# A change to a kernel

A Trainium2 kernel in raw Bass. Each change is traced through the code before it is run; then its result is given, and at the end why.

## The inputs

From the reference program:

~~~python
D_MODEL = 1024
BATCH = 1
SEQ = 1024
DEPTH = 1
DEC_BATCH = 8
DEC_SEQ = 1
PAST_LEN = 8192
PAGE_SIZE = 128
D_CONV = D_MODEL // 2
CONV_W = 31
D_GMLP = D_MODEL // 2
GMLP_HEADS = 8
GMLP_HEAD_DIM = D_GMLP // GMLP_HEADS
CHUNK = 128
IN_W = 2 * D_CONV + 2 * D_GMLP + 2 * D_MODEL
PEER_HEADS = 8
N_KEYS = 128
N_EXPERTS = N_KEYS * N_KEYS
D_KEY = 256
TOPK = 16
PEER_BLOCK = 128
EPS = 1e-6
kernel_name = "hybrid_conv_gmlp_peer_adaln_step"
_drawn_inputs = setup_inputs
def setup_inputs(seed: int = 0) -> dict:
    key = jax.random.key(seed)
    ks = jax.random.split(key, 32)
    def nrm(k, shape, scale):
        return scale * jax.random.normal(k, shape, jnp.float32)
    L = DEPTH
    return {
        "x_prompt": nrm(ks[0], (BATCH, SEQ, D_MODEL), 1.0),
        "x_sample": nrm(ks[1], (DEC_BATCH, DEC_SEQ, D_MODEL), 1.0),
        "state_conv": nrm(ks[2], (DEPTH, DEC_BATCH, CONV_W - 1, D_CONV), 0.5),
        "c_prompt": nrm(ks[3], (BATCH, D_MODEL), 1.0),
        "c_sample": nrm(ks[4], (DEC_BATCH, D_MODEL), 1.0),
        "w_ada": nrm(ks[5], (L, D_MODEL, 6 * D_MODEL), 0.5 * D_MODEL ** -0.5),
        "b_ada": nrm(ks[6], (L, 6 * D_MODEL), 0.02),
        "g_mix": 1.0 + nrm(ks[7], (L, D_MODEL), 0.05),
        "w_in": nrm(ks[8], (L, D_MODEL, IN_W), D_MODEL ** -0.5),
        "w_dw": nrm(ks[9], (L, CONV_W, D_CONV), CONV_W ** -0.5),
        "b_dw": nrm(ks[10], (L, D_CONV), 0.02),
        "g_cn": 1.0 + nrm(ks[11], (L, D_CONV), 0.05),
        "b_cn": nrm(ks[12], (L, D_CONV), 0.02),
        "w_conv_out": nrm(ks[13], (L, D_CONV, D_MODEL), D_CONV ** -0.5),
        "g_v": 1.0 + nrm(ks[14], (L, D_GMLP), 0.05),
        "b_v": nrm(ks[15], (L, D_GMLP), 0.02),
        "w_s": nrm(ks[16], (L, GMLP_HEADS, CHUNK, CHUNK), CHUNK ** -0.5),
        "b_s": 1.0 + nrm(ks[17], (L, GMLP_HEADS, CHUNK), 0.1),
        "w_gmlp_out": nrm(ks[18], (L, D_GMLP, D_MODEL), D_GMLP ** -0.5),
        "w_out": nrm(ks[19], (L, D_MODEL, D_MODEL), D_MODEL ** -0.5),
        "g_ffn": 1.0 + nrm(ks[20], (L, D_MODEL), 0.05),
        "w_q": nrm(ks[21], (L, D_MODEL, PEER_HEADS * D_KEY), D_MODEL ** -0.5),
        "k1": nrm(ks[22], (L, N_KEYS, D_KEY // 2), (D_KEY // 2) ** -0.5),
        "k2": nrm(ks[23], (L, N_KEYS, D_KEY // 2), (D_KEY // 2) ** -0.5),
        "u_tab": nrm(ks[24], (L, N_EXPERTS, D_MODEL), D_MODEL ** -0.5),
        "v_tab": nrm(ks[25], (L, N_EXPERTS, D_MODEL), (PEER_HEADS * TOPK) ** -0.5),
        "g_final": 1.0 + nrm(ks[26], (D_MODEL,), 0.05),
    }
def setup_inputs(seed=0):
    import zlib
    import numpy as np
    out = dict(_drawn_inputs(seed))
    spreads = {}
    factors = {'b_dw': 8.0,
     'g_cn': 8.0,
     'b_cn': 8.0,
     'b_v': 2.855,
     'b_s': 3.538,
     'g_ffn': 8.0,
     'w_q': 4.125,
     'k1': 4.097,
     'k2': 4.193,
     'u_tab': 4.589,
     'v_tab': 4.108}
    for name, (base, spread) in spreads.items():
        noise = np.random.default_rng([zlib.crc32(name.encode()), seed]).standard_normal(out[name].shape)
        drawn = base * np.exp(spread * noise) if base else spread * noise
        out[name] = __import__('jax').numpy.asarray(drawn.astype(out[name].dtype))
    for name, factor in factors.items():
        out[name] = (out[name] * factor).astype(out[name].dtype)
    return out
~~~

## The kernel

This version passes the check below. Parts that the changes do not touch are left out, as marked.

~~~python
from contextlib import ExitStack
import numpy as np
import concourse.bass as bass
from concourse import mybir
D = 1024
NP = 1024
NS = 8
NT = NP + NS
P = 128
KC = D // P
DC = 512
CC = DC // P
W = 31
NB = NP // P
NBT = NB + 1
H = 8
HD = 64
NCH = 2 * H
TOP = 16
NKEY = 128
EPS = 1e-6
ROWS = [16, 8, 5, 4, 3, 2, 2, 2] + [1] * 8
NC = sum(ROWS)
LOW = -3.0e38
NSLOT = H * TOP
RING = 5
RING_1 = RING + 8
PIECE = 1024
STARTS = [0, 2, 5]
NB1 = STARTS[-1]
NBL = NBT - NB1
SB = NBL - 1
GT = (NBL - 1) * P + NS
NBG = max(b - a for a, b in zip(STARTS, STARTS[1:]))
NBM = max(NBG, NBL)
GX = max(NBG * P, GT)
AW = max(NBG, NBL - 1) * P + W - 1
ROWS_1, ROWS_2 = 8, 10
LAST = len(STARTS)
QUAD = 32
NQ = P // QUAD
PAIRS = NSLOT * P // (2 * P)
HALF = PAIRS // 2
SPAIRS = NS // 2
NPAIRS = NB * PAIRS + SPAIRS
SAMPLE_AT = (NB - 1) * PAIRS
ROUTE_PIECES = 10
NORM_STEP = 2
WIDE_AT = NB1 * PAIRS
PE_BASE, DVE_BASE = 1.6, 3.0
ROUTE_LOADS = [1.6, 1.6, 3.9, 3.6, 5.5, 5.5, 5.5, 8.4, 0.7, 3.5]
class Group:
    def to(self, name, n):
        return self.S[name], self.base.get(name, 0) + n
def totals(g):
    nb, ng = g.nb, g.ng
    out = {}
    for names, n in (("sum_sq xs_ready xT_mm nT_done", 2 * nb), ("mean_sq root", 2),
                     ("gate_mm lin_mm sig_a a_done u_mm u_done", CC * ng), ("sig_y y_done", CC),
                     ("v_mm v_stat v_root v_done sg_mm sg_done t2b_mm n2_done sm_diff sm_exp routes", nb),
                     ("conv", CC * W), ("gb_mm ob_mm sig_b mb_done ga_mm oa_mm sig_g m_done", KC * ng),
                     ("mean_mm sq_act var_mm std_act", ng), ("yc yn_done gt_mm gt_done tables", 1),
                     ("wo_mm x1_done", 4 * nb), ("q_mm", NCH * ng), ("q_done s_mm s_done", NCH)):
        out |= dict.fromkeys(names.split(), n)
    return out
def gap(n):
    for _ in range(n):
        yield
def place(at):
    if SAMPLE_AT <= at < SAMPLE_AT + SPAIRS:
        return None, 0, at - SAMPLE_AT
    at -= SPAIRS if at >= SAMPLE_AT else 0
    return at // PAIRS, at % PAIRS // HALF, at % HALF
def half_start(h):
    return HALF * h + (SPAIRS if h >= 2 * (NB - 1) else 0)
def buffer_plan():
    plan, uses, newest = [], [0] * ROWS_2, [None] * ROWS_2
    for at in range(NPAIRS):
        tiles = []
        for _ in range(2):
            free = range(ROWS_1 if at < WIDE_AT else ROWS_2)
            r = min(free, key=lambda i: -1 if newest[i] is None else newest[i])
            tiles.append((r, uses[r], newest[r]))
            uses[r] += 1
            newest[r] = at
        plan.append(tiles)
    return plan
PLAN = buffer_plan()
def build(nc, t):
    f32, u32 = mybir.dt.float32, mybir.dt.uint32
    ALU, ACT, AX = mybir.AluOpType, mybir.ActivationFunctionType, mybir.AxisListType
    ctx = ExitStack()
    with ctx:
        def sb(name, shape, dt=f32):
            return ctx.enter_context(nc.sbuf_tensor(name, shape, dt))
        def part(area, at, *shape):
            names = "abc"[:len(shape)]
            spec = "p (%s) -> p %s" % (" ".join(names), " ".join(names))
            return area[:, at:at + int(np.prod(shape))].rearrange(spec, **dict(zip(names, shape)))
# ... lines 100 to 103 left out
        squares = part(big, 6 * 2 * D, KC * GX // D, D)
        more_rows = sb("more_rows", [P, (ROWS_1 - 6) * 2 * D]) if ROWS_1 > 6 else None
        tables_at = 2 * NBG * H * NC
        mbuf_size = max(KC * GX, tables_at + NBG * H * TOP + H * NC, NBL * H * TOP + H * NC + 2 * TOP * NC)
# ... lines 108 to 146 left out
        gate = sb("gate", [P, 4, NQ, QUAD])
        gate_n = sb("gate_n", [P, NSLOT])
        sigc = gate[:, 0, :, :].rearrange("p a b -> p (a b)")[:, 0:KC * (1 + NS)].rearrange("p (k n) -> p k n", k=KC)
        wd = sb("wd", [P, 8, QUAD])
        mask = sb("mask", [P, QUAD])
# ... lines 152 to 154 left out
        eye8 = sb("eye8", [P, NS, NS])
# ... lines 156 to 172 left out
        gel = sb("gel", [P, 8])
        idxs = sb("idxs", [P, NS], u32)
        gsT = keys[:, 1, 0:NS]
        sT = keys[:, 0, 0:64].rearrange("p (a b) -> p a b", a=2)
        wmask = keys[:, 0, 64:64 + NS * NS].rearrange("p (a b) -> p a b", a=NS)
        def row(r):
            if r < 6:
                return big[:, r * 2 * D:(r + 1) * 2 * D]
            if r < ROWS_1:
                return more_rows[:, (r - 6) * 2 * D:(r - 5) * 2 * D]
            if r < 8:
                return big[:, (12 + 2 * (r - ROWS_1)) * D:(14 + 2 * (r - ROWS_1)) * D]
            return w1[:, 0:2 * D] if r == 8 else arena[:, 0:2 * D]
        ps = ctx.enter_context(nc.psum_tensor("ps", [P, 8, 512], f32))
        def bank2(b):
            return ps[:, b:b + 2, :].rearrange("p b n -> p (b n)")
        def pair(i):
            return 2 + 2 * (i % 3)
# ... lines 191 to 194 left out
        S = {n: ctx.enter_context(nc.semaphore(n)) for n in group_names}
        S |= {f"{n}{g}": ctx.enter_context(nc.semaphore(f"{n}{g}")) for n in ("x_in", "out_x1") for g in range(1, LAST + 1)}
        for n in """c_in small_in gfin_in consts masked sigmoid_c silu ada_mm ada_row adaT_mm mod_done
# ... lines 198 to 200 left out
            S[n] = ctx.enter_context(nc.semaphore(n))
        s_piece = [ctx.enter_context(nc.semaphore(f"piece{i}")) for i in range(RING_1)]
        s_row = [ctx.enter_context(nc.semaphore(f"rows{i}")) for i in range(ROWS_2)]
        def width(b):
            return P if b < NB else NS
# ... lines 206 to 225 left out
        GROUPS = []
# ... lines 227 to 231 left out
        before = {g.n: GROUPS[g.n - 2] for g in GROUPS[1:]}
        def group_of(b):
            return GROUPS[max(i for i in range(LAST) if STARTS[i] <= b)]
        def cols(b):
            i = b - group_of(b).blocks[0]
            return slice(i * P, i * P + width(b))
        w_in, pieces, first_piece = t["w_in"], [], {}
        ada_piece = []
        def half_pieces(kind, src, i, done, count):
            for rows in range(2):
                pieces.append((kind, src, 2 * i + rows, done, count))
        def ada_pieces(lo, hi):
            for i in range(lo, hi):
                ada_piece.append(len(pieces))
                half_pieces("ada", t["w_ada"], i, S["ada_mm"], i + 1)
# ... lines 247 to 270 left out
        def piece(n):
            k = KC if pieces[n][0] in ("in", "wq") else KC // 2
            return home(n).rearrange("p (k n) -> p k n", k=k)
        def rows_of(n, c):
            return piece(n + c // (KC // 2))[:, c % (KC // 2), :]
# ... lines 276 to 283 left out
        def home(n):
            slot = slot_of[n]
            if slot < RING:
                return wring[:, slot * PIECE:(slot + 1) * PIECE]
            if slot < RING + 4:
                return big[:, (8 + slot - RING) * D:(9 + slot - RING) * D]
            return xr[:, slot - RING - 4, :]
        def norm_loads(g):
            yield from [(0.1, 0.1)] * (g.nb + 7)
            yield from [(1.5, 2.0)] * (2 * g.nb)
# ... lines 294 to 326 left out
        def later_turns(g):
            return [(g, turn) for turn in range(1, g.nb)]
# ... lines 329 to 373 left out
        def x1_again(b):
            return homes[b]
        gfin = homes[NBT]
        finals = list(range(NB - 1)) + [NB, NB - 1]
        SMALL_IN = 16 * (4 + CC + 2 * H + 2)
        block = ctx.enter_context(nc.Block())
        @block.sync
        def _(sp):
# ... lines 382 to 385 left out
            def load(n):
                kind, src, col, _, _ = pieces[n]
                if user_ahead[n] is not None:
                    done, count = pieces[user_ahead[n]][3:]
                    sp.wait_ge(done, count)
                sp.dma_start(home(n), src[col]).then_inc(s_piece[slot_of[n]], 16)
# ... lines 392 to 399 left out
            for h in range(H):
                at = slice(HD * (h % 2), HD * (h % 2) + HD)
                sp.dma_start(bs[at, h // 2, :], t["b_s"][h:h + 1, :].broadcast_to([HD, P])).then_inc(S["small_in"], 16)
                sp.dma_start(w00[at, h // 2:h // 2 + 1], t["w_s00"][h:h + 1, :].broadcast_to([HD, 1])
                             ).then_inc(S["small_in"], 16)
            for i, name in enumerate(("g_v", "b_v")):
                sp.dma_start(rowv[:, i, :], t[name].broadcast_to([P, DC])).then_inc(S["small_in"], 16)
            def spill(g):
                sp.wait_ge(*g.to("x1_done", 4 * g.nb))
                for b in g.blocks:
                    w = width(b)
                    sp.dma_start(t["x1_rows"][b * P:b * P + w, :], g.xn[0:w, b - g.blocks[0], :]).then_inc(g.S["out_x1"], 16)
            def with_spill(n, g):
                load(n)
                if pieces[n][0] == "wq" and pieces[n][2] == 3:
                    spill(g)
            def bring_x(g):
                for b in g.blocks:
                    sp.dma_start(xn1[:, b, :], t["x"][b * P:(b + 1) * P, :]).then_inc(g.S["x_in"], 16)
# ... lines 419 to 451 left out
            sp.wait_ge(S["out_hist"], 16 * (1 + CC))
            sp.wait_ge(*GL.to("routes", GL.nb))
            for g in GROUPS:
                sp.wait_ge(*g.to("out_x1", 16 * g.nb))
            for b in range(NBT):
                w = width(b)
                sp.dma_start(x1_again(b)[0:w, :], t["x1_rows"][b * P:b * P + w, :]).then_inc(S["x1_back"], 16)
            sp.dma_start(gfin, t["g_final"].broadcast_to([P, D])).then_inc(S["gfin_in"], 16)
            for n, b in enumerate(finals):
                w = width(b)
# ... lines 462 to 465 left out
        def _(pe):
            mmul = nc.tensor.matmul
            def arrived(n):
                pe.wait_ge(s_piece[slot_of[n]], 16 * (turn_of[n] + 1))
            def ada_turn(n):
                pe.wait_ge(S["ada_row"], n + 1)
                for j in range(2):
                    at = (2 * n + j) * (1 + NS)
                    mm = mmul(ps[:, 1, at:at + 1 + NS], mod_rows[:, (2 * n + j) * P:(2 * n + j + 1) * P],
                              mask[:, 0:1 + NS], start=True, stop=True)
                mm.then_inc(S["adaT_mm"], 1)
# ... lines 477 to 494 left out
            def front(g):
                s, tg, ng, nb = g.S, g.tg, g.ng, g.nb
                n = first_piece[g.n]
                def tiles(n, col, gi, out, done, src=nT, k=KC):
                    for c in range(k):
                        mm = mmul(out, piece(n)[:, c, col:col + P], src[:, c, gi * tg:(gi + 1) * tg],
                                  start=(c == 0), stop=(c == k - 1))
                        if c == k - 1:
                            mm.then_inc(done, 1)
                        if c % 4 == 3:
                            yield
                def norm(turn):
                    yield from gap(nb + 8)
                    for i, b in enumerate(g.blocks):
                        w = width(b)
                        pe.wait_ge(*g.to("xs_ready", turn * nb + i + 1))
                        if i >= 3:
                            pe.wait_ge(*g.to("nT_done", turn * nb + i - 2))
                        for c in range(KC):
                            mm = nc.tensor.transpose(bank2(pair(i))[:, c * P:c * P + w], xs[0:w, i % 2, c * P:(c + 1) * P],
                                                     ident[0:w, 0:w])
                        mm.then_inc(s["xT_mm"], 1)
                        yield from gap(2)
# ... lines 518 to 660 left out
                for ch in range(NCH + 3):
# ... lines 662 to 669 left out
                    if ch >= 2 and ch - 2 < NCH:
# ... lines 671 to 674 left out
                        for i in range(g.nf):
                            mm = mmul(ps[:, 6 + k % 2, i * P:(i + 1) * P], qbuf[:, k % 2, i * P:(i + 1) * P],
                                      keys[:, k % 2, :], start=True, stop=True)
                        mm.then_inc(s["s_mm"], 1)
                    yield
                yield from gap(4)
                if g.n == LAST:
                    pe.wait_ge(*g.to("q_done", NCH))
                    for ch in range(NCH):
                        mm = mmul(ps[0:NS, 2 + ch // 4, (ch % 4) * P:(ch % 4 + 1) * P], qs[:, ch, :], keys[:, ch % 2, :],
                                  start=True, stop=True)
                    mm.then_inc(S["qs_mm"], 1)
                    pe.wait_ge(*g.to("s_done", NCH))
                    for c in range(KC):
                        mm = nc.tensor.transpose(bank2(6)[0:NS, c * P:(c + 1) * P], mod[:, 5 * KC + c, 1:1 + NS], ident[:])
                    mm.then_inc(s["gt_mm"], 1)
                yield from gap(36)
            for _ in front(G1):
                pass
            def value(at):
                b, half, m = place(at)
                rows = [row(tile[0]) for tile in PLAN[at]]
                pe.wait_ge(S["weights"], at + 1)
                if b is None:
                    if m == 0:
                        pe.wait_ge(S["acc_read"], 2 * (NB - 1) - 1)
                    for k in (2 * m, 2 * m + 1):
                        for h in range(2):
                            mm = mmul(ps[QUAD * h:QUAD * h + NS, 0, :], wmask[:, k, :],
                                      rows[k % 2][:, D + 512 * h:D + 512 * (h + 1)],
                                      start=(k == 0), stop=(k == NS - 1))
                else:
                    if m == 0 and at == half_start(2 * (NB - 1)):
                        pe.wait_ge(S["acc_read"], 2 * (NB - 1) + 1)
                    elif m == 0 and 2 * b + half >= 2:
                        pe.wait_ge(S["acc_read"], 2 * b + half - 1)
                    for h in range(2):
                        for jj in range(2):
                            j = 2 * h + jj
                            mm = mmul(ps[QUAD * j:QUAD * (j + 1), half, :], wd[:, 2 * (at % 4) + jj, :],
                                      rows[jj][:, D + 512 * h:D + 512 * (h + 1)],
                                      start=(m == 0), stop=(m == HALF - 1))
                mm.then_inc(S["rows_used"], 1)
            def sample_x(k):
                if k >= 3:
                    pe.wait_ge(S["dots"], SAMPLE_AT + (k - 3) // 2 + 1)
                for half in range(2):
                    mm = mmul(ps[:, pair(k) + half, :], ident[0:NS, k:k + 1].broadcast_to([NS, P]),
                              xn2[0:NS, SB, 512 * half:512 * (half + 1)], start=True, stop=True)
                mm.then_inc(S["xb_mm"], 1)
            made = [0]
            def begin(at):
                b, _, m = place(at)
                if b is None:
                    while made[0] < min(NS, max(3, 2 * m + 2)):
                        sample_x(made[0])
                        made[0] += 1
            beside_peer(begin, value, {g.n: front(g) for g in GROUPS[1:]}, lambda at: None, share=0.5)
        @block.scalar
        def _(act_):
            ac = nc.scalar.activation
            k_ = [0]
            act_.wait_ge(S["c_in"], 64)
            ac(sigc, cT[:, :, 0:1 + NS], ACT.Sigmoid).then_inc(S["sigmoid_c"], 1)
            def ada_rows(lo, hi):
                for i in range(lo, hi):
                    act_.wait_ge(S["ada_mm"], i + 1)
                    ac(mod_rows[:, i * 256:(i + 1) * 256], ps[:, 7 * (i % 2), 0:256], ACT.Copy
                       ).then_inc(S["ada_row"], 1)
            def replicate(h, c):
                b, half = h // 2, h % 2
                j, q = 2 * half + c // NQ, c % NQ
                if c == 0:
                    g = group_of(b)
                    act_.wait_ge(*g.to("n2_done", b - g.blocks[0] + 1))
                    if h >= 2:
                        act_.wait_ge(S["dots"], half_start(h - 2) + HALF)
                xn = xn1[:, b, :] if b < NB1 else xn2[:, b - NB1, :]
                made = ac(xr[QUAD * q:QUAD * (q + 1), j, :], xn[QUAD * j:QUAD * (j + 1), :], ACT.Copy)
                if c == 7:
                    made.then_inc(S["xr_ready"], 1)
            def front(g):
                s, tg, ng, nb = g.S, g.tg, g.ng, g.nb
                if g.n >= 2:
                    yield from gap(2)
                def norm(turn):
                    for i, b in enumerate(g.blocks):
                        w = width(b)
                        x = (x_first if g.n == LAST and turn == 0 else g.xn)[0:w, i, :]
                        n_sq = KC * GX // D
                        out = squares[0:w, i % n_sq, :]
# ... lines 766 to 770 left out
                        if i >= n_sq:
                            act_.wait_ge(*g.to("sum_sq", turn * nb + i - n_sq + 1))
                        ac(out, x, ACT.Square, accum_out=stat[0:w, 0, b:b + 1]).then_inc(s["sum_sq"], 1)
                        yield
                    yield from gap(2)
                    act_.wait_ge(*g.to("mean_sq", turn + 1))
                    lo, hi = g.blocks[0], g.blocks[-1] + 1
                    ac(stat[:, 1, lo:hi], stat[:, 0, lo:hi], ACT.Sqrt).then_inc(s["root"], 1)
                    if g.n == 1 and turn == 0:
                        ada_rows(0, 8)
# ... lines 781 to 786 left out
                for i in range(CC * ng):
# ... lines 788 to 793 left out
                    k_[0] += 1
                    ac(sig[:, i % 2, 0:tg], ps[:, pair(i), 0:tg], ACT.Tanh, scale=0.5).then_inc(S["act_chain"], 1)
                    act_.wait_ge(S["act_chain"], k_[0])
                    ac(sig[:, i % 2, 0:tg], sig[:, i % 2, 0:tg], ACT.Copy, scale=0.5, bias=0.5).then_inc(s["sig_a"], 1)
                    yield
                yield from gap(5)
                if g.n >= 2:
                    act_.wait_ge(*before[g.n].to("routes", before[g.n].nb))
                for i in range(CC * ng):
                    c, gi = i // ng, i % ng
                    yield
                    act_.wait_ge(*g.to("u_mm", i + 1))
                    ac(uT[:, c, gi * tg:(gi + 1) * tg], ps[:, 2 + i % 6, 0:tg], ACT.Copy).then_inc(s["u_done"], 1)
                    yield
                yield from gap(5)
                for i in range(nb + 2):
                    yield
                    if i >= 2:
                        b = g.blocks[i - 2]
                        w = width(b)
                        act_.wait_ge(*g.to("v_stat", i - 1))
                        ac(vroot[0:w, b:b + 1], mv[0:w, b, 1:2], ACT.Sqrt, bias=eps[0:w, :]).then_inc(s["v_root"], 1)
                    yield from gap(3)
                if g.n == 1:
                    ada_rows(8, 16)
                yield from gap(4 + 2 * nb + 5)
                def gates(gate_sem, sig_sem, done):
                    for i in range(KC * ng):
                        yield from gap(2)
                        act_.wait_ge(*g.to(gate_sem, i + 1))
                        if i >= 2:
                            act_.wait_ge(*g.to(done, i - 1))
                        ac(sig[:, i % 2, 0:tg], ps[:, pair(i), 0:tg], ACT.Tanh, scale=0.5).then_inc(s[sig_sem], 1)
                        yield
                    yield from gap(5)
# ... lines 829 to 835 left out
                for gi in range(ng):
                    at = slice(gi * tg, (gi + 1) * tg)
                    ac(ysq[:, :, at], yT[:, :, at], ACT.Square).then_inc(s["sq_act"], 1)
                    yield
                yield from gap(3)
                act_.wait_ge(*g.to("var_mm", ng))
                for gi in range(ng):
                    ac(rbc[:, gi * tg:(gi + 1) * tg], ps[:, 4 + gi, 0:tg], ACT.Sqrt, bias=eps[:]).then_inc(s["std_act"], 1)
                yield from gap(4)
                act_.wait_ge(*g.to("yn_done", 1))
# ... lines 846 to 857 left out
                elif g.n == LAST:
                    act_.wait_ge(*g.to("v_done", nb))
                    act_.wait_ge(*g.to("sg_done", nb))
                    ac(gts, bank2(6)[0:NS, :], ACT.Copy, scale=0.5)
                ac(g.gt1, bank2(2), ACT.Copy, scale=0.5).then_inc(s["gt_done"], 1)
                yield from gap(2)
                yield from gap(8 * nb + 3)
                yield from norm(1)
                yield from gap(5)
                for i, b in enumerate(g.blocks):
# ... lines 868 to 870 left out
                    if i == 0:
                        act_.wait_ge(*g.to("out_x1", 16 * nb))
                    ac(g.xn[0:w, i, :], bank2(pair(i))[0:w, :], ACT.Copy).then_inc(s["n2_done"], 1)
                    yield
                yield from gap(3)
# ... lines 876 to 892 left out
                if g.n == LAST:
                    act_.wait_ge(*g.to("gt_mm", 2))
                    act_.wait_ge(*g.to("x1_done", 4 * nb))
                    ac(gts, bank2(6)[0:NS, :], ACT.Copy).then_inc(s["gt_done"], 1)
                yield from gap(11 + 8 * ng if g.n == LAST else 11)
                next(g.numerators)
                yield from gap(5)
            def numerators(g):
                for turn, i in enumerate(g.order):
                    act_.wait_ge(*g.to("sm_diff", turn + 1))
                    ac(gate_n[:], gate_n[:], ACT.Exp).then_inc(g.S["sm_exp"], 1)
                    yield
            for g in GROUPS:
                g.numerators = numerators(g)
            for _ in front(G1):
                pass
            def gelu(at):
                c = 2 * (at % 4)
                if at >= 4:
                    act_.wait_ge(S["rows_used"], at - 3)
                act_.wait_ge(S["dots"], at + 1)
                if place(at)[0] is None:
                    last = ac(gel[:, c:c + 2], act[:, c:c + 2], ACT.Gelu)
                else:
                    for jj in range(2):
                        last = ac(wd[:, c + jj, :], mask[:], ACT.Gelu, scale=act[:, c + jj:c + jj + 1])
                last.then_inc(S["gelu"], 1)
            def square(n):
                b = finals[n]
                w = width(b)
                act_.wait_ge(S["x2_done"], n + 1)
                if n >= 2:
                    act_.wait_ge(S["fin_sq"], n - 1)
                ac(part(w2, 0, 2, D)[0:w, n % 2, :], x1_again(b)[0:w, :], ACT.Square, accum_out=stat[0:w, 0, n:n + 1]
                   ).then_inc(S["fin_sq"], 1)
            def root(turn, lo, hi):
                act_.wait_ge(S["fin_ms"], turn)
                ac(stat[:, 1, lo:hi], stat[:, 0, lo:hi], ACT.Sqrt).then_inc(S["fin_root"], 1)
            exps = {route_pieces[first + 6]: g for g, _, first in routing}
            copies = {half_start(h - 1) + 20 + c: (h, c) for h in range(2, 2 * NB) for c in range(8)}
            last_block = half_start(2 * (NB - 1))
            def extra(at):
                if at in exps:
                    next(exps[at].numerators)
                if at in copies:
                    replicate(*copies[at])
                n, rest = divmod(at - last_block - 1, NORM_STEP)
                if rest == 0 and 3 <= n < NB + 3:
                    square(n - 3)
                if rest == 0 and n == NB + 4:
                    root(1, 0, NB)
# ... lines 944 to 947 left out
        def _(pool):
# ... lines 949 to 954 left out
            gp.iota(iota[:], [[1, NC]], base=0, channel_multiplier=0, allow_small_or_imprecise_dtypes=True)
            gp.memset(eye8[:], 0.0).then_inc(S["pool_chain"], 1)
            pool.wait_ge(S["pool_chain"], 1)
            gp.affine_select(out=eye8[:], in_=eye8[:], compare_op=ALU.not_equal, fill=1.0, base=0,
# ... lines 959 to 962 left out
            gp.affine_select(out=wsT, in_=wsT, compare_op=ALU.is_ge, fill=0.0, base=0,
                             pattern=[[0, H], [1, P]], channel_multiplier=-1).then_inc(S["masked"], 1)
            def fetch(r, index):
                gp.indirect_dma_start(row(r), None, t["experts"],
                                      bass.IndirectOffsetOnAxis(ap=index, axis=0)).then_inc(s_row[r], 16)
            for at in range(NPAIRS):
                b, half, m = place(at)
# ... lines 970 to 973 left out
                elif m == 0 and half == 0 and b > 0:
                    g = group_of(b)
                    pool.wait_ge(*g.to("routes", b - g.blocks[0] + 1 if b < NB - 1 else g.nb))
                if at == WIDE_AT:
                    pool.wait_ge(*GL.to("q_mm", NCH * GL.ng))
# ... lines 979 to 981 left out
                for jj in range(2):
                    r, _, earlier = PLAN[at][jj]
                    if earlier is not None:
                        pool.wait_ge(S["rows_used"], earlier + 1)
                    if b is None:
                        fetch(r, idxs[:, 2 * m + jj:2 * m + jj + 1])
# ... lines 988 to 990 left out
        def _(dve):
            v = nc.vector
            k_ = [0]
            def link(ins):
                k_[0] += 1
                ins.then_inc(S["dve_chain"], 1)
                dve.wait_ge(S["dve_chain"], k_[0])
            def rsqrt(lo, hi):
                sq_, root_, out, tmp = (stat[:, i, lo:hi] for i in range(4))
                link(v.reciprocal(out, root_))
                link(v.tensor_tensor(tmp, out, out, ALU.mult))
                link(v.tensor_tensor(tmp, tmp, sq_, ALU.mult))
                link(v.tensor_scalar(tmp, tmp, -0.5, 1.5, ALU.mult, ALU.add))
                link(v.tensor_tensor(out, out, tmp, ALU.mult))
# ... lines 1005 to 1009 left out
            def modulation(lo, hi, turn):
                dve.wait_ge(S["adaT_mm"], hi // 2)
                link(v.tensor_tensor(mod[:, lo:hi, :],
                                     ps[:, 1, lo * (1 + NS):hi * (1 + NS)].rearrange("p (k n) -> p k n", n=1 + NS),
                                     bada[:, lo:hi].unsqueeze(2).broadcast_to([P, hi - lo, 1 + NS]), ALU.add))
                sc, gg, kk = ((scale1, gmix, 1), (scale2, gffn, 4))[turn]
                v.scalar_tensor_tensor(out=sc[:], in0=mod[:, kk * KC:(kk + 1) * KC, :], scalar=1.0,
                                       in1=gg[:].unsqueeze(2).broadcast_to([P, KC, 1 + NS]),
                                       op0=ALU.add, op1=ALU.mult).then_inc(S["mod_done"], 1)
                dve.wait_ge(S["mod_done"], turn + 1)
            def front(g):
# ... lines 1021 to 1026 left out
                    def scaled(i):
                        w = width(g.blocks[i])
                        if i >= 2:
                            dve.wait_ge(*g.to("xT_mm", turn * nb + i - 1))
                        x = x_first if g.n == LAST and turn == 0 else g.xn
                        v.tensor_scalar(xs[0:w, i % 2, :], x[0:w, i, :], stat[0:w, 2, lo + i:lo + i + 1], None, ALU.mult
                                        ).then_inc(s["xs_ready"], 1)
# ... lines 1034 to 1096 left out
                def conv(count):
                    for n in range(taps[0], min(taps[0] + count, CC * W)):
                        kk, c = n // CC, n % CC
                        y = yT[:, c, 0:g.np]
                        if kk == 0:
                            ins = v.tensor_scalar(y, aT[:, c, 0:g.np], wdw[:, c, 0:1], cvec[:, 0, c:c + 1], ALU.mult, ALU.add)
                        else:
                            dve.wait_ge(*g.to("conv", before_ + n - CC + 1))
                            ins = v.scalar_tensor_tensor(out=y, in0=aT[:, c, kk:kk + g.np], scalar=wdw[:, c, kk:kk + 1],
                                                         in1=y, op0=ALU.mult, op1=ALU.add)
                        ins.then_inc(s["conv"], 1)
                        taps[0] += 1
                def conv_gap(n):
                    for _ in range(n):
                        conv(taps_per_step[g.n])
                        yield
# ... lines 1113 to 1157 left out
                if g.n >= 2:
                    dve.wait_ge(*before[g.n].to("routes", before[g.n].nb))
                    dve.wait_ge(*before[g.n].to("wo_mm", 4 * before[g.n].nb))
                for i in range(KC * ng):
# ... lines 1162 to 1194 left out
                def add_m(i):
                    j, gi = i // ng, i % ng
                    m = mT[:, j, gi * tg:(gi + 1) * tg]
                    dve.wait_ge(S["dve_chain"], chain_at[i])
                    v.tensor_tensor(m, m, prod[:, i % 2, 0:tg], ALU.add).then_inc(s["m_done"], 1)
# ... lines 1200 to 1239 left out
                def top16(scores, out, w, reps):
                    def at(x, o, half):
                        return x[0:w, o[0], o[1], 8 * half:8 * half + 8]
                    for sc, o in zip(scores, out):
# ... lines 1244 to 1288 left out
                    def first(x):
                        return x[:, :, 0, a:a + 1].broadcast_to([P, nb * H, n_]) if a < 8 else x[:, :, 0, 8:16]
                    def second(x):
                        return x[:, :, 1, 0:n_] if a < 8 else x[:, :, 1, 0:1].broadcast_to([P, nb * H, n_])
# ... lines 1293 to 1302 left out
            def to_quads(out, slots):
                by_quad = slots.rearrange("p (m s) -> p s m", s=NQ)
                for j in range(NQ):
                    for q in range(NQ):
                        last = v.tensor_copy(out[QUAD * q:QUAD * (q + 1), j, :], by_quad[QUAD * j:QUAD * (j + 1), q, :])
                return last
            def route(g, turn):
# ... lines 1310 to 1331 left out
                link(v.tensor_copy(smx[:, 0:H], best[:, :, 0]))
                v.tensor_tensor(best, best, smx[:, 0:H].unsqueeze(2).broadcast_to([P, H, TOP]), ALU.subtract
                                ).then_inc(s["sm_diff"], 1)
                yield
                for hp in range(4):
                    p_ = g.posf[:, i * H + 2 * hp:i * H + 2 * hp + 2, :]
                    c_ = g.cid[:, i * H + 2 * hp:i * H + 2 * hp + 2, :]
                    link(v.tensor_tensor(g.eq.rearrange("p h k n -> p (h k) n"),
                                         p_.rearrange("p h k -> p (h k)").unsqueeze(2).broadcast_to([P, 2 * TOP, NC]),
                                         iota[:].unsqueeze(1).broadcast_to([P, 2 * TOP, NC]), ALU.is_equal))
                    link(v.tensor_tensor(g.eq, g.eq, c_.unsqueeze(2).broadcast_to([P, 2, TOP, NC]), ALU.mult))
                    at = slice(2 * hp * TOP, (2 * hp + 2) * TOP)
                    link(v.tensor_reduce(eid_s[:, at].rearrange("p (h k) -> p h k", k=TOP), g.eq, AX.X, ALU.add))
                    if b == 0:
                        to_quads(eid[:, 0, :, 8 * hp:8 * hp + 8], eid_s[:, at]).then_inc(S["first_ids"], 1)
                    elif b < NB and hp == 3:
                        if b >= 4:
                            dve.wait_ge(S["rows_used"], PAIRS * (b - 3))
                        link(to_quads(eid[:, b % 4, :, :], eid_s[:]))
                    yield
                dve.wait_ge(*g.to("sm_exp", turn + 1))
                link(v.tensor_reduce(smx[:, 0:H], best, AX.X, ALU.add))
                link(v.reciprocal(smx[:, 0:H], smx[:, 0:H]))
                yield
                last = v.tensor_tensor(best, best, smx[:, 0:H].unsqueeze(2).broadcast_to([P, H, TOP]), ALU.mult)
                if b < NB:
                    link(last)
                    last = to_quads(gate[:, b % 4, :, :], gate_n[:])
                last.then_inc(s["routes"], 1)
                dve.wait_ge(*g.to("routes", turn + 1))
                yield
            for _ in front(G1):
                pass
            def dots(at):
                b, half, m = place(at)
                if b is not None and m == 0:
                    dve.wait_ge(S["xr_ready"], 2 * b + half + 1)
                for jj in range(2):
                    r, turn, _ = PLAN[at][jj]
                    x = xr[:, 2 * half + jj, :]
                    dve.wait_ge(s_row[r], 16 * (turn + 1))
                    if b is None:
                        dve.wait_ge(S["xb_mm"], 2 * m + jj + 1)
                        x = bank2(pair(2 * m + jj))
                    c = 2 * (at % 4) + jj
                    last = v.scalar_tensor_tensor(out=row(r)[:, 0:D], in0=row(r)[:, 0:D], scalar=1.0, in1=x,
                                                  op0=ALU.mult, op1=ALU.mult, accum_out=act[:, c:c + 1])
                last.then_inc(S["dots"], 1)
            def weigh(at):
                b, half, m = place(at)
                dve.wait_ge(S["gelu"], at + 1)
                c = 2 * (at % 4)
                if b is None:
                    for jj in range(2):
                        k = 2 * m + jj
                        last = v.tensor_scalar(wmask[:, k, :], eye8[:, k, :], gel[:, c + jj:c + jj + 1], gsT[:, k:k + 1],
                                               ALU.mult, ALU.mult)
                else:
                    last = v.tensor_tensor(wd[:, c:c + 2, :], wd[:, c:c + 2, :],
                                           gate[:, b % 4, 2 * half:2 * half + 2, m:m + 1].broadcast_to([P, 2, QUAD]), ALU.mult)
                last.then_inc(S["weights"], 1)
            ends = [half_start(h) + HALF - 1 for h in range(2 * NB)]
            ends.insert(2 * (NB - 1), SAMPLE_AT + SPAIRS - 1)
            def take_acc(n):
                dve.wait_ge(S["rows_used"], ends[n] + 1)
                for h in range(2):
                    part_ = slice(512 * h, 512 * (h + 1))
                    if n == 2 * (NB - 1):
                        out, acc, by = xn2[0:NS, SB, part_], ps[QUAD * h:QUAD * h + NS, 0, :], gts[:, part_]
                    else:
                        b, half = (n - (n > 2 * (NB - 1))) // 2, (n - (n > 2 * (NB - 1))) % 2
                        at = slice(2 * QUAD * half, 2 * QUAD * (half + 1))
                        by_half = slice(2 * QUAD * h, 2 * QUAD * (h + 1))
                        out = (xn1[at, b, part_] if b < NB1 else xn2[at, b - NB1, part_])
                        acc, by = ps[by_half, half, :], gt2[by_half, part_]
                    last = v.tensor_tensor(out, acc, by, ALU.mult)
                last.then_inc(S["acc_read"], 1)
            def x2(n):
                b = finals[n]
                w = width(b)
                xn = xn1[:, b, :] if b < NB1 else xn2[:, b - NB1, :]
                v.tensor_tensor(x1_again(b)[0:w, :], x1_again(b)[0:w, :], xn[0:w, :], ALU.add).then_inc(S["x2_done"], 1)
            def mean_squares(turn, lo, hi):
                dve.wait_ge(S["fin_sq"], hi)
                v.tensor_scalar(stat[:, 0, lo:hi], stat[:, 0, lo:hi], 1.0 / D, EPS, ALU.mult, ALU.add
                                ).then_inc(S["fin_ms"], 1)
            def y(n):
                b = finals[n]
                w = width(b)
                v.scalar_tensor_tensor(out=x1_again(b)[0:w, :], in0=x1_again(b)[0:w, :], scalar=stat[0:w, 2, n:n + 1],
                                       in1=gfin[0:w, :], op0=ALU.mult, op1=ALU.mult).then_inc(S["y_ready"], 1)
            def early_norm():
                dve.wait_ge(S["x1_back"], 16 * NBT)
                dve.wait_ge(S["gfin_in"], 16)
                yield from gap(3)
                dve.wait_ge(S["acc_read"], 2 * NB - 1)
                for n in range(NB):
                    x2(n)
# ... lines 1430 to 1439 left out
            def to_slots():
                for r in range(4):
                    at = slice(32 * r, 32 * r + 32)
                    v.transpose(sT[at, 0, :], eid_s[0:32, at])
                    last = v.transpose(sT[at, 1, :], gate_n[0:32, at])
                link(last)
                link(v.tensor_copy(gsT[:], sT[:, 1, 0:NS]))
                v.tensor_copy(idxs[:], sT[:, 0, 0:NS]).then_inc(S["idxs_ready"], 1)
                dve.wait_ge(S["idxs_ready"], 1)
                yield
            def later_routes():
                for g, turn, _ in routing:
                    yield from route(g, turn)
                    if g.blocks[g.order[turn]] == NB:
                        yield from to_slots()
            routes, norms = later_routes(), early_norm()
            def extra(at):
                if at in route_pieces:
                    next(routes, None)
                if at - 2 in ends:
                    take_acc(ends.index(at - 2))
                if at >= half_start(2 * (NB - 1)) and (at - half_start(2 * (NB - 1))) % NORM_STEP == 0:
                    next(norms, None)
            dve.wait_ge(S["mask_made"], 1)
            beside_peer(dots, weigh, {g.n: front(g) for g in GROUPS[1:]}, extra)
            take_acc(2 * NB)
            dve.wait_ge(S["acc_read"], 2 * NB + 1)
            x2(NB)
            mean_squares(2, NB, NBT)
# ... lines 1469 to 1471 left out
def kernel(**inputs):
# ... lines 1473 to 1475 left out
    def cm(v):
        return v.reshape(-1, P).T
    def by_piece(v, width):
        k, n = v.shape[0] // P, v.shape[1] // width
        return v.reshape(k, P, n, width).transpose(2, 1, 0, 3).reshape(n, P, k * width)
    def by_half_piece(v, width):
        k, n = v.shape[0] // P // 2, v.shape[1] // width
        return v.reshape(2, k, P, n, width).transpose(3, 0, 2, 1, 4).reshape(2 * n, P, k * width)
# ... lines 1484 to 1517 left out
    for name, v in ins.items():
        v = np.ascontiguousarray(v)
        arrays[f"in_{name}"] = v
        t[name] = nc.dram_tensor(f"in_{name}", v.shape, mybir.dt.from_np(v.dtype), kind="ExternalInput").ap()
    for name, shape in outs.items():
        t[name] = nc.dram_tensor(name, shape, mybir.dt.float32, kind="ExternalOutput").ap()
    for name, shape in scratch.items():
        t[name] = nc.dram_tensor(name, shape, mybir.dt.float32, kind="Internal").ap()
# ... lines 1526 to 1532 left out
~~~

## The check

Each version is built for the chip and then run in the instruction-level simulator with its race detector on. The run must end, and the outputs must be finite and agree with the reference within bounds. A version can fail by a data race, a semaphore race, a deadlock, NaN or inf, wrong values, a read of memory that it has not written, or a refusal by the build. The simulator fills memory that was never written with NaN and refuses most reads of bytes that still belong to an earlier tile.

## Change 1, to the kernel above

~~~diff
--- before.py
+++ after.py
@@ -77,12 +77,12 @@
     plan, uses, newest = [], [0] * ROWS_2, [None] * ROWS_2
     for at in range(NPAIRS):
         tiles = []
-        for _ in range(2):
+        for jj in range(2):
             free = range(ROWS_1 if at < WIDE_AT else ROWS_2)
             r = min(free, key=lambda i: -1 if newest[i] is None else newest[i])
             tiles.append((r, uses[r], newest[r]))
             uses[r] += 1
-            newest[r] = at
+            newest[r] = 2 * at + jj
         plan.append(tiles)
     return plan
 PLAN = buffer_plan()
@@ -693,31 +693,29 @@
                 pass
             def value(at):
                 b, half, m = place(at)
-                rows = [row(tile[0]) for tile in PLAN[at]]
-                pe.wait_ge(S["weights"], at + 1)
-                if b is None:
-                    if m == 0:
-                        pe.wait_ge(S["acc_read"], 2 * (NB - 1) - 1)
-                    for k in (2 * m, 2 * m + 1):
-                        for h in range(2):
-                            mm = mmul(ps[QUAD * h:QUAD * h + NS, 0, :], wmask[:, k, :],
-                                      rows[k % 2][:, D + 512 * h:D + 512 * (h + 1)],
+                if b is None and m == 0:
+                    pe.wait_ge(S["acc_read"], 2 * (NB - 1) - 1)
+                elif m == 0 and at == half_start(2 * (NB - 1)):
+                    pe.wait_ge(S["acc_read"], 2 * (NB - 1) + 1)
+                elif m == 0 and 2 * b + half >= 2:
+                    pe.wait_ge(S["acc_read"], 2 * b + half - 1)
+                for jj in range(2):
+                    values = row(PLAN[at][jj][0])[:, D:2 * D]
+                    pe.wait_ge(S["weights"], 2 * at + jj + 1)
+                    for h in range(2):
+                        at_h = slice(512 * h, 512 * (h + 1))
+                        if b is None:
+                            k = 2 * m + jj
+                            mm = mmul(ps[QUAD * h:QUAD * h + NS, 0, :], wmask[:, k, :], values[:, at_h],
                                       start=(k == 0), stop=(k == NS - 1))
-                else:
-                    if m == 0 and at == half_start(2 * (NB - 1)):
-                        pe.wait_ge(S["acc_read"], 2 * (NB - 1) + 1)
-                    elif m == 0 and 2 * b + half >= 2:
-                        pe.wait_ge(S["acc_read"], 2 * b + half - 1)
-                    for h in range(2):
-                        for jj in range(2):
+                        else:
                             j = 2 * h + jj
-                            mm = mmul(ps[QUAD * j:QUAD * (j + 1), half, :], wd[:, 2 * (at % 4) + jj, :],
-                                      rows[jj][:, D + 512 * h:D + 512 * (h + 1)],
+                            mm = mmul(ps[QUAD * j:QUAD * (j + 1), half, :], wd[:, 2 * (at % 4) + jj, :], values[:, at_h],
                                       start=(m == 0), stop=(m == HALF - 1))
-                mm.then_inc(S["rows_used"], 1)
+                    mm.then_inc(S["rows_used"], 1)
             def sample_x(k):
                 if k >= 3:
-                    pe.wait_ge(S["dots"], SAMPLE_AT + (k - 3) // 2 + 1)
+                    pe.wait_ge(S["dots"], 2 * SAMPLE_AT + k - 2)
                 for half in range(2):
                     mm = mmul(ps[:, pair(k) + half, :], ident[0:NS, k:k + 1].broadcast_to([NS, P]),
                               xn2[0:NS, SB, 512 * half:512 * (half + 1)], start=True, stop=True)
@@ -748,7 +746,7 @@
                     g = group_of(b)
                     act_.wait_ge(*g.to("n2_done", b - g.blocks[0] + 1))
                     if h >= 2:
-                        act_.wait_ge(S["dots"], half_start(h - 2) + HALF)
+                        act_.wait_ge(S["dots"], 2 * (half_start(h - 2) + HALF))
                 xn = xn1[:, b, :] if b < NB1 else xn2[:, b - NB1, :]
                 made = ac(xr[QUAD * q:QUAD * (q + 1), j, :], xn[QUAD * j:QUAD * (j + 1), :], ACT.Copy)
                 if c == 7:
@@ -907,16 +905,24 @@
             for _ in front(G1):
                 pass
             def gelu(at):
+                b, half, m = place(at)
                 c = 2 * (at % 4)
-                if at >= 4:
-                    act_.wait_ge(S["rows_used"], at - 3)
-                act_.wait_ge(S["dots"], at + 1)
-                if place(at)[0] is None:
-                    last = ac(gel[:, c:c + 2], act[:, c:c + 2], ACT.Gelu)
-                else:
-                    for jj in range(2):
-                        last = ac(wd[:, c + jj, :], mask[:], ACT.Gelu, scale=act[:, c + jj:c + jj + 1])
-                last.then_inc(S["gelu"], 1)
+                for jj in range(2):
+                    if at >= 4 and b is None:
+                        act_.wait_ge(S["rows_used"], 2 * (at - 3))
+                    elif at >= 4:
+                        act_.wait_ge(S["rows_used"], 2 * (at - 4) + jj + 1)
+                    act_.wait_ge(S["dots"], 2 * at + jj + 1)
+                    if b is None:
+                        ac(gel[:, c + jj:c + jj + 1], act[:, c + jj:c + jj + 1], ACT.Gelu).then_inc(S["gelu"], 1)
+                    else:
+                        if m == 0 and jj == 0 and half == 0:
+                            g = group_of(b)
+                            act_.wait_ge(*g.to("routes", g.order.index(b - g.blocks[0]) + 1))
+                        ac(wd[:, c + jj, :], mask[:], ACT.Gelu, scale=act[:, c + jj:c + jj + 1]).then_inc(S["gelu"], 1)
+                        act_.wait_ge(S["gelu"], 2 * at + jj + 1)
+                        ac(wd[:, c + jj, :], wd[:, c + jj, :], ACT.Copy,
+                           scale=gate[:, b % 4, 2 * half + jj, m:m + 1]).then_inc(S["weights"], 1)
             def square(n):
                 b = finals[n]
                 w = width(b)
@@ -1346,7 +1352,7 @@
                         to_quads(eid[:, 0, :, 8 * hp:8 * hp + 8], eid_s[:, at]).then_inc(S["first_ids"], 1)
                     elif b < NB and hp == 3:
                         if b >= 4:
-                            dve.wait_ge(S["rows_used"], PAIRS * (b - 3))
+                            dve.wait_ge(S["rows_used"], 2 * PAIRS * (b - 3))
                         link(to_quads(eid[:, b % 4, :, :], eid_s[:]))
                     yield
                 dve.wait_ge(*g.to("sm_exp", turn + 1))
@@ -1373,27 +1379,23 @@
                     if b is None:
                         dve.wait_ge(S["xb_mm"], 2 * m + jj + 1)
                         x = bank2(pair(2 * m + jj))
+                    if at >= 4 and jj == 0:
+                        dve.wait_ge(S["gelu"], 2 * (at - 3))
                     c = 2 * (at % 4) + jj
-                    last = v.scalar_tensor_tensor(out=row(r)[:, 0:D], in0=row(r)[:, 0:D], scalar=1.0, in1=x,
-                                                  op0=ALU.mult, op1=ALU.mult, accum_out=act[:, c:c + 1])
-                last.then_inc(S["dots"], 1)
+                    v.scalar_tensor_tensor(out=row(r)[:, 0:D], in0=row(r)[:, 0:D], scalar=1.0, in1=x,
+                                           op0=ALU.mult, op1=ALU.mult, accum_out=act[:, c:c + 1]).then_inc(S["dots"], 1)
             def weigh(at):
-                b, half, m = place(at)
-                dve.wait_ge(S["gelu"], at + 1)
-                c = 2 * (at % 4)
-                if b is None:
+                if place(at)[0] is None:
+                    c = 2 * (at % 4)
                     for jj in range(2):
-                        k = 2 * m + jj
-                        last = v.tensor_scalar(wmask[:, k, :], eye8[:, k, :], gel[:, c + jj:c + jj + 1], gsT[:, k:k + 1],
-                                               ALU.mult, ALU.mult)
-                else:
-                    last = v.tensor_tensor(wd[:, c:c + 2, :], wd[:, c:c + 2, :],
-                                           gate[:, b % 4, 2 * half:2 * half + 2, m:m + 1].broadcast_to([P, 2, QUAD]), ALU.mult)
-                last.then_inc(S["weights"], 1)
+                        k = 2 * place(at)[2] + jj
+                        dve.wait_ge(S["gelu"], 2 * at + jj + 1)
+                        v.tensor_scalar(wmask[:, k, :], eye8[:, k, :], gel[:, c + jj:c + jj + 1], gsT[:, k:k + 1],
+                                        ALU.mult, ALU.mult).then_inc(S["weights"], 1)
             ends = [half_start(h) + HALF - 1 for h in range(2 * NB)]
             ends.insert(2 * (NB - 1), SAMPLE_AT + SPAIRS - 1)
             def take_acc(n):
-                dve.wait_ge(S["rows_used"], ends[n] + 1)
+                dve.wait_ge(S["rows_used"], 2 * (ends[n] + 1))
                 for h in range(2):
                     part_ = slice(512 * h, 512 * (h + 1))
                     if n == 2 * (NB - 1):
~~~

### Trace

1. The hunks, in the diff's order.
 - `buffer_plan`: `newest[r]` now holds a tile number, `2 * at + jj`, not a pair number.
 - `value` (TensorE): `weights` is awaited and `rows_used` incremented per tile; the matmul order becomes jj, then h.
 - `sample_x` and `replicate`: `dots` thresholds in tiles.
 - `gelu` (ScalarE): per-tile waits. For prompt tiles a new in-place `ACT.Copy` on `wd` scaled by `gate` increments `weights`, and a `routes` wait is added.
 - `route`: the `rows_used` threshold is doubled.
 - `dots` (VectorE): a new `gelu` wait, and one increment per tile.
 - `weigh` (VectorE): acts only for sample pairs, incrementing `weights` per tile.
 - `take_acc`: the `rows_used` threshold is doubled.

2. Constants. `PAIRS` = 128·128/256 = 64, `HALF` = 32, `SPAIRS` = 4, `SAMPLE_AT` = 448, `NPAIRS` = 516. Sample pairs are 448..451, and `half_start(14)` = 448 + 4 = 452. Tile counts end at 1032.

3. Row plan. Is a row reused too early? Pool waits `rows_used` ≥ `earlier + 1`, where `earlier` is now a tile number; tile 2·at+jj is finished when `rows_used` is 2·at+jj+1. The units agree. Two tiles of one pair cannot choose the same row, because the first choice becomes the newest entry. Closed by `newest[r] = 2 * at + jj`.

4. `value`. With `b is None` and m = 1, the first branch fails and both `elif` tests stop at `m == 0`, so `2 * b` is never evaluated. At 448 the wait is `acc_read` ≥ 13; at 452 it is 15; at 484 it is 14. For a prompt pair jj = 0 writes quadrants 0 and 2, and jj = 1 writes 1 and 3, each started only at m = 0. The PSUM page says zero regions are per bank and quadrant, so splitting the pair lets no group clear another. Sample k = 0..7 accumulates in bank 0, quadrants 0 and 1, in the old k-then-h order. The increment sits on the second h matmul, and the TensorE page states that matmuls complete in program order.

5. `dots` consumers. `sample_x(3)` waits 897, tile k = 0 of the same `pair`; k = 5 waits 899, tile k = 2; k = 7 waits 901, tile k = 4. `replicate` for h = 2 waits 2·32 = 64, and for h = 15 waits 2·448 = 896. These are the exact last readers.

6. `rows_used` consumers. `route` for b = 4 waits 128, which is all of block 0, before `eid` and later `gate` slot 0 are rewritten. The new ScalarE reads of `gate` are covered too, since each `rows_used` follows the matmul that needed that tile's Copy. `take_acc(14)` waits 2·452 = 904, and the last one waits 1032.

7. `act` and `wd` reuse. `dots(4)` waits `gelu` ≥ 2, so both columns of pair 0 have been read by Gelu. `gelu(4)`, jj = 0, waits `rows_used` ≥ 1, so TensorE has finished with `wd` column 0. At 452, jj = 0, the value is 897, past the last `wd` user of that column (444, tile 888). For samples, `gelu(448)` waits 2·445 = 890, and `gel` columns 0..7 are written once over 448..451. No reuse is exposed.

8. New Copy. `act_.wait_ge(S["gelu"], 2 * at + jj + 1)` stands between Gelu and the in-place Copy. The scale is `[P, 1]` fp32 in SBUF, like Gelu's scale; the ScalarE page allows per-partition pointer scales. `gate` for block b is written before `routes`, and ScalarE waits `g.order.index(b - g.blocks[0]) + 1`. Block 0 waits 1, whose Exp comes from `next(g.numerators)` in ScalarE's own `front`, ahead of the loop. The contents of `order` are left out, but every turn indexes it.

9. `weights` now has two incrementing engines: ScalarE for prompt tiles, VectorE for sample tiles. Values: ScalarE takes it to 896 at pair 447, VectorE to 904 over 448..451, and ScalarE to 905 at 452. Are both hand-overs ordered?
 - 447 to 448: `weigh(448)` waits `gelu` ≥ 897, and ScalarE issues that Gelu after the Copy that brings 896. ScalarE's queue is strict FIFO per the PSUM page, so this hand-over holds if completion follows that order.
 - 451 to 452: ScalarE at 452, jj = 0 waits `rows_used` ≥ 2·(452−4)+0+1 = 897, `dots` ≥ 905 and `routes` for block 7, then its own `gelu`. The 897 proves only that the matmuls of tile 896 (k = 0) are done, hence that `weights` had reached 897. It says nothing of VectorE's increments 898..904.

10. Does `dots` ≥ 905 supply the order? Only if VectorE issues `weigh(451)` before `dots(452)`. That order is in `beside_peer`, which is left out. The printed lines bound it: `extra(at)` calls `take_acc(ends.index(at - 2))`, which needs the weights of pair at−2, so `weigh` trails `dots` by at most about two pairs. `gelu(at)` itself waits for `dots(at)`, and `act`, `wd` and `gel` are four pairs deep, which serves a loop where `weigh` trails `dots`. Zero delay would stall VectorE on ScalarE at every sample pair. A delay of one or two is likely, though not printed.

11. With a delay of one, VectorE's queue is `dots(452)` jj = 0, jj = 1, then `weigh(451)`. The jj = 0 dot makes `dots` 905. While the 1024-element jj = 1 dot runs, ScalarE can do a 32-column Gelu and Copy and add one to `weights`. `weights` stands at 902 from `weigh(450)`, so it becomes 903. TensorE's `pe.wait_ge(S["weights"], 903)` for tile k = 6 is then met by ScalarE's increment for tile 904, with `wmask[:, 6, :]` not yet written. Even if VectorE wins, nothing orders the two increments. Before the change one engine made every increment, so this ambiguity is new.

12. Could another wait close it? ScalarE's jj = 1 at 452 waits `rows_used` ≥ 898, still short of 902..904. `routes` for block 7 concerns routing only. `acc_read` ≥ 15 is awaited by TensorE at 452, after the affected waits, and not by ScalarE. ScalarE's sample branch never waits for `weigh`. No printed line closes it.

13. Deadlock. `dots(455)` waits `gelu` ≥ 904, that is `gelu(451)`, which waits `rows_used` ≥ 896, fed by ScalarE's Copies at 447. `take_acc(14)` in `extra(453)` needs value(451), whose weights are issued by then. No cycle appears.

14. Weighing. Counts, reuse waits and operands hold. The one open place is the shared `weights` semaphore at pair 451 to 452, where VectorE and ScalarE increments can both meet TensorE's waits for 903 and 904 whenever `weigh` trails `dots`. The consequent early read of `wmask` would follow from it, so the semaphore race ranks first. The reservation is the unseen order in `beside_peer`; zero delay would close the fault. The forecast is a semaphore race.

Verdict before the run: it fails with a semaphore race (chance of passing: 17 in 100).

### Result

The version passed the check. It also gave the right result on a Trainium2 chip.

## Why change 1 passed

A near version failed with a data race:

~~~text
RaceCondition: Single-core race (core 0)
WRITE(act) without proper synchronization with prior op READ(act) which is Activation instruction #1598, but this WRITE is only synchronized with Activation instructions through #1597.
Prior Instruction I-10523 : ACT Activation wait:S[dots]>=633 out=[dt.float32@wd_set:[[256, 128], [1, 32]]] in=[dt.float32@mask_set:[[32, 128], [1, 32]], 0, dt.float32@act_set:[[8, 128], [1, 1]], 0] func=ActivationFunctionType.Gelu  update:S[gelu]++1
[cut]
~~~

From that version to this one:

~~~diff
--- before.py
+++ after.py
@@ -1380,4 +1380,6 @@
                         dve.wait_ge(S["xb_mm"], 2 * m + jj + 1)
                         x = bank2(pair(2 * m + jj))
+                    if at >= 4 and jj == 0:
+                        dve.wait_ge(S["gelu"], 2 * (at - 3))
                     c = 2 * (at % 4) + jj
                     v.scalar_tensor_tensor(out=row(r)[:, 0:D], in0=row(r)[:, 0:D], scalar=1.0, in1=x,
~~~

The fragile place is `act`, a ring of four pairs: `dots(at)` overwrites the columns `gelu(at - 4)` reads. Before the change every `weigh` waited on `gelu` in VectorE's queue. Now `weigh` does nothing for prompt pairs, so `dve.wait_ge(S["gelu"], 2 * (at - 3))` must order the overwrite; its count covers both tiles of pair at−4.

The near version lacks only that wait. Its message names a Gelu with `S[dots]>=633`, which is tile 632, pair 316, column 0. The next writer of that column is, likely, tile 640 of pair 320, and `WIDE_AT` = 5·64 = 320.

Up to there eight rows rotate. A tile's row is fetched only after `rows_used` passes the tile eight earlier, and its matmul followed that tile's Gelu, so the chain orders `act` by accident. Tile 640 takes a fresh row, with `earlier` None. VectorE's newest order on ScalarE then comes through tile 639, whose row waited for tile 631 and so for its Copy, or through the wait of `dots(320)` for `xr_ready` ≥ 11, which `replicate(10, 7)` raises in `extra(315)`. Either could be #1597, just before that Gelu; the printed lines do not tell which. With ten rows the chain reaches only ten tiles back.

The deciding rule comes from the code and the message: a write needs a wait that covers the previous reader on another engine.

The trace in hindsight. Step 10 went wrong. "A delay of one or two is likely, though not printed" was taken from the stall cost and the four-pair depth of `act`, `wd` and `gel`. Those bounds, and `take_acc(ends.index(at - 2))`, equally allow `weigh(451)` before `dots(452)`. In that order `dots` ≥ 905 follows VectorE's increments to 904, and step 11's race is gone. The passing run with the detector on makes that order likely, but no printed line or message names it. Steps 11 and 12 hold only under that delay; step 14 ranked the conditional fault first.

Step 7 rightly closed `act` with the new wait, but did not ask what the wait replaced. `free = range(ROWS_1 if at < WIDE_AT else ROWS_2)` against `act`'s eight columns shows that the row chain covers it only before pair 320. Step 3 checked the plan for its units and for row reuse, not for what else it orders.

To carry over. When a change takes a wait out of one engine's queue, check each buffer that wait ordered, including where a ring grows: here eight rows hid the `act` hazard and ten exposed it.
